# A change to a kernel

A Trainium2 kernel in raw Bass. Each change is traced through the code before it is run; then its result is given, and at the end why.

## The inputs

From the reference program:

~~~python
D_MODEL = 1024
BATCH = 1
SEQ = 256
DEPTH = 2
ATTN_HEADS = 8
ATTN_KV_HEADS = 2
ATTN_HEAD_DIM = D_MODEL // ATTN_HEADS
ATTN_WIDTH = ATTN_HEADS * ATTN_HEAD_DIM
ATTN_KV_WIDTH = ATTN_KV_HEADS * ATTN_HEAD_DIM
ATTN_ROT_DIM = ATTN_HEAD_DIM // 4
IDX_HEADS = 8
IDX_DIM = 64
IDX_ROT_DIM = IDX_DIM // 4
INDEX_TOPK = 256
Q_BLOCK = 128
ROPE_THETA = 500000.0
GDN_HEADS = 8
GDN_DK = 128
GDN_DV = 128
GDN_QK_WIDTH = GDN_HEADS * GDN_DK
GDN_WIDTH = GDN_HEADS * GDN_DV
GDN_QKV_WIDTH = 2 * GDN_QK_WIDTH + GDN_WIDTH
CONV_K = 4
CHUNK = 64
N_BRANCH = 2
NORM_EPS = 1e-6
IN_SPLITS = [
    ATTN_WIDTH,
    ATTN_KV_WIDTH,
    ATTN_KV_WIDTH,
    ATTN_WIDTH,
    IDX_HEADS * IDX_DIM,
    IDX_DIM,
    IDX_HEADS,
    GDN_QKV_WIDTH,
    GDN_WIDTH,
    GDN_HEADS,
    GDN_HEADS,
    N_BRANCH * D_MODEL,
]
IN_COLS = sum(IN_SPLITS)
IN_SPLIT_IDX = [sum(IN_SPLITS[:i + 1]) for i in range(len(IN_SPLITS) - 1)]
N_MIXERS = 4
HEADS_PER_GROUP = 4
NSA_HEADS = HEADS_PER_GROUP
def setup_inputs(seed=0):
    out = dict(first_inputs(seed))
    for name, value in second_inputs(seed + 1).items():
        if name != "x":
            out[name + "_2"] = value
    return out
def setup_inputs(seed=0):
    import zlib
    import numpy as np
    out = dict(_drawn_inputs(seed))
    spreads = {}
    factors = {'gdn_norm_gain': 2.714,
     'nsa_qk_gain_2': 4.113,
     'diff_qk_gain_2': 3.167,
     'gla_norm_2': 3.37,
     'hgrn_norm_2': 3.337,
     'ple_norm_2': 38.636,
     'diff_lambda_2': 4.219,
     'diff_norm_2': 5.619,
     'norm_ffn_2': 3.002}
    for name, (base, spread) in spreads.items():
        noise = np.random.default_rng([zlib.crc32(name.encode()), seed]).standard_normal(out[name].shape)
        drawn = base * np.exp(spread * noise) if base else spread * noise
        out[name] = __import__('jax').numpy.asarray(drawn.astype(out[name].dtype))
    for name, factor in factors.items():
        out[name] = (out[name] * factor).astype(out[name].dtype)
    return out
~~~

## The kernel

This version passes the check below. Parts that the changes do not touch are left out, as marked.

~~~python
import math
from contextlib import ExitStack
import numpy as np
import concourse.bass as bass
from concourse import mybir
P = 128
S = 256
T = S // P
D = 1024
KD = D // P
DEPTH = 2
F32 = mybir.dt.float32
# ... lines 13 to 29 left out
HD = 64
# ... lines 31 to 34 left out
NE = 8
# ... lines 36 to 49 left out
def blocks_kernel(nc, A, out):
    ctx = ExitStack()
    with ctx:
        sems = {}
        def sem(name):
            if name not in sems:
                sems[name] = ctx.enter_context(nc.semaphore(name))
            return sems[name]
        CHAINS = {
# ... lines 59 to 61 left out
            "gdn_by_scalar": ("gdn_ln", "gdn_eg", "gdn_osq", "gdn_oroot"),
# ... lines 63 to 68 stand in the diff
            "dsa_by_vector": ("dsa_kms", "dsa_roped"),
# ... lines 70 to 73 left out
        CHAINED = {name: (chain, i, len(names)) for chain, names in CHAINS.items() for i, name in enumerate(names)}
        def signal(name):
            return sem(CHAINED[name][0] if name in CHAINED else name)
        def reached(name, times):
            if name in CHAINED:
                _, i, n = CHAINED[name]
                return n * (times - 1) + i + 1
            return times
# ... lines 82 to 84 left out
        X = x_t[:, :].rearrange("p (t d) -> p t d", t=T)
        ht_t = sb("hT", KD * S)
        HT = ht_t[:, :].rearrange("p (k s) -> p k s", k=KD)
        xn_t = sb("xn", T * D)
        XN = xn_t[:, :].rearrange("p (t d) -> p t d", t=T)
        mix_t = sb("mix", T * D)
# ... lines 91 to 95 left out
        ONES = ones_t[:, :]
# ... lines 97 to 115 left out
        cols_t = sb("param_cols", 64 + 192)
# ... lines 117 to 136 left out
        LBC = rows(2 * 4)
# ... lines 138 to 148 left out
        XGAIN = MIX
# ... lines 150 to 152 left out
        POSF = small(T)
# ... lines 154 to 161 left out
        area = sb("area", AREA)
        def view(a, n):
            assert a + n <= AREA
            return area[:, a:a + n]
        psum = ctx.enter_context(nc.psum_tensor("psum", [P, 8, 512], F32))
        PS = psum[:, :, :]
# ... lines 168 to 173 left out
            def do(self, ins):
                self.n += 1
                ins.then_inc(self.own, 1)
                self.eng.wait_ge(self.own, self.n)
            def after(self, ins, name):
                told[name] = told.get(name, 0) + 1
                self.eng.wait_ge(signal(name), reached(name, told[name]))
# ... lines 181 to 184 left out
        TILES, LOADS = [], []
        def half_view(n, shape):
            k, w = shape
            r = slot_of(n)
            return ring[:, r * HALF:r * HALF + k * w].rearrange("p (k w) -> p k w", k=k)
        def kview(w):
            return w.rearrange("(k p) n -> p k n", p=P)
        def tile(group, w, c0, n, evac, nk=KD):
# ... lines 193 to 200 left out
            TILES.append(dict(group=group, n=n, c0=c0, evac=evac, first=first, halves=nk // per, per=per, nk=nk,
                              end=len(LOADS), bank=bank))
        def span(group, w, c0, c1, evac, nk=KD):
# ... lines 204 to 215 left out
        def pieced(group, w, pieces, narrow=None):
# ... lines 217 to 231 left out
        for L in range(DEPTH):
# ... lines 233 to 241 left out
        for L in range(DEPTH):
# ... lines 243 to 245 left out
            for q in range(4):
                src = A["nsa_cmp_w1_2"][L].rearrange("j (l d) n -> j d l n", d=HD)
# ... lines 248 to 279 left out
        def place(n):
# ... lines 281 to 292 left out
        def group(name, L):
            return [g for g, d in enumerate(TILES) if d["group"] == (name, L)]
        def evacuated(g):
            kind, (name, L) = TILES[g]["evac"], TILES[g]["group"]
            if name in ("out", "out2"):
                return "x_updated", {"out": (1, 3), "out2": (7, 13)}[name][L] + TILES[g]["c0"] // 512
            return "gemm_out_" + kind, sum(1 for d in TILES[:g + 1] if d["evac"] == kind and d["group"][0] not in ("out", "out2"))
        def acc(g):
            d = TILES[g]
            if d.get("narrow"):
                return PS[:, d["bank"], :].rearrange("p (t c) -> p t c", t=T)
            return PS[:, d["bank"]:d["bank"] + 2, :]
        def landed(eng, n):
            eng.wait_ge(sem(f"landed{slot_of(n)}"), LANDED[n])
        def used(n):
            return n + 1
        def gemm_begin(pe, g):
            before = [b for b in range(g) if TILES[b]["bank"] == TILES[g]["bank"]]
            if before:
                name, value = evacuated(before[-1])
                pe.wait_ge(sem(name), value)
        def gemm_steps(pe, gs, lhs, fresh=None, fine=False):
# ... lines 315 to 332 left out
                                last.then_inc(sem("weights_used"), 1)
# ... lines 334 to 373 left out
        def transposes(blocks, bank0):
            for b, block in enumerate(blocks):
                for t in range(T):
                    src = block(t)
# ... lines 378 to 383 left out
        def x_half(eng, n, half):
            if n == 0:
                eng.wait_ge(sem(("x_left_loaded", "x_right_loaded")[half]), 16)
            else:
                eng.wait_ge(sem("x_updated"), 2 * n - 1 + half)
# ... lines 389 to 392 left out
        def row_squares(eng, src, half, t, sums):
            c = slice(512 * half, 512 * half + 512)
            dst, into = XN[:, t, c], sums[:, 2 * half + t:2 * half + t + 1]
            if eng is nc.scalar:
                return nc.scalar.activation(dst, src[:, t, c], ACT.Square, accum_out=into)
            dst = view(2048, 512) if src is XGAIN else dst
# ... lines 399 to 405 stand in the diff
                x_half(s.eng, n, half)
                for t in range(T):
                    if (half, t) in squared_by_vector(n):
                        continue
# ... lines 410 to 416 left out
            if n < DEPTH:
                s.eng.wait_ge(sem("unscaled_used"), unscaled_used(n, SPREAD_AT) + 1)
                s.after(nc.scalar.activation(RSTDT, SCALES, ACT.Copy).then_inc(sem("norm_scales_out"), 1), "norm_scales_out")
# ... lines 420 to 434 left out
        def gained_residual_dve(s, name, L, n, gain):
            for half, g in enumerate(group(name, L)):
                d = TILES[g]
                s.eng.wait_ge(sem("weights_used"), used(d["end"] - 1))
# ... lines 439 to 482 left out
        def scaled_dve(s, L):
            s.eng.wait_ge(sem("norm_scales_out"), L + 1)
            for k in range(KD):
                if k < KD - 1:
                    s.eng.wait_ge(sem("unscaled_used"), unscaled_used(L, k))
                else:
                    s.eng.wait_ge(sem("weights_used"), used(TILES[group("ba", L)[0]]["end"] - 1))
                ins = nc.vector.tensor_tensor(HT[:, k, :], HT[:, k, :], RSTDT, ALU.mult).then_inc(sem("ht_ready"), 1)
# ... lines 491 to 520 left out
        def norm_pe(pe, n, half):
            if n == DEPTH + 1:
                pe.wait_ge(sem("xf_ready"), half + 1)
                src = XGAIN
            else:
                x_half(pe, n, half)
                src = X
# ... lines 528 to 535 left out
                keep_busy(3, 3)
        U = view(0, T * (QKV0)).rearrange("p (t c) -> p t c", t=T)
# ... lines 538 to 543 stand in the diff
                gemm_begin(pe, g)
                landed(pe, d["first"])
                w = half_view(d["first"], (KD, d["n"]))
                for k in range(KD):
                    pe.wait_ge(sem("ht_ready"), fresh_from(L) + k + 1)
                    for t in range(T):
                        last = nc.tensor.matmul(acc(g)[:, t, 0:d["n"]], ht_lhs(k, t), w[:, k, :], start=k == 0, stop=k == KD - 1)
                    last.then_inc(sem("unscaled_used" if k < KD - 1 else "weights_used"), 1)
                    if k == SPREAD_AT:
                        rstd_ready(pe, L)
                        for t in range(T):
                            last = nc.tensor.matmul(SCALES[:, t * P:(t + 1) * P], bc(RSTD[:, t:t + 1], [P, P]), IDENT,
                                                    start=True, stop=True)
# ... lines 557 to 569 stand in the diff
                    landed(pe, d["first"] + h)
                for j in range(4):
                    for k in range(KD):
# ... lines 573 to 575 left out
                        last = nc.tensor.matmul(
                            acc(g)[:, j // 2, (j % 2) * S:(j % 2) * S + S],
                            half_view(n, (4, 512))[:, k % 4, j * P:(j + 1) * P], HT[:, k, :],
# ... lines 579 to 586 stand in the diff
            pe.wait_ge(signal("gdn_g"), reached("gdn_g", L + 1))
            for c in range(2):
                nc.tensor.matmul(PS[:, 6, c * GH:c * GH + GH], UPPER, G3[:, c, :], start=True, stop=True)
            nc.tensor.matmul(PS[:, 6, 2 * GH:3 * GH], ONES, G3[:, 0, :], start=True, stop=True)\
# ... lines 591 to 594 left out
            sums(1)
            for _ in range(16):
                next(p1)
        def proj1_act(s, L, p1):
            def conv_silu(j):
                s.eng.wait_ge(sem("conv_done"), 6 * L + j + 1)
# ... lines 601 to 607 stand in the diff
                        .then_inc(sem("gdn_logs"), 1), "gdn_logs")
                s.after(nc.scalar.activation((SQ, RN)[hq], (SQ, RN)[hq], ACT.Exp, scale=-0.5)
                        .then_inc(sem("gdn_rsqrt"), 1), "gdn_rsqrt")
            for g in group("ba", L):
                s.eng.wait_ge(sem("weights_used"), used(TILES[g]["end"] - 1))
                for a, lo, hi, where in (BA_PARTS[1], BA_PARTS[2], BA_PARTS[0]):
                    for t in range(T):
                        dst = U[:, t, lo:hi] if where == "U" else P1B[:, t, D:W_P1B]
                        ins = nc.scalar.activation(dst, acc(g)[:, t, a:a + hi - lo], ACT.Copy, scale=RSTD[:, t:t + 1])
                        if (a, t) == (0, T - 1):
                            s.after(ins.then_inc(sem("gemm_out_act"), 1), "gemm_out_act")
                        else:
                            s.do(ins)
            for t in range(T):
# ... lines 622 to 624 left out
                    s.do(ins)
# ... lines 626 to 634 stand in the diff
                    s.eng.wait_ge(signal("dsa_kms"), reached("dsa_kms", L + 1))
# ... lines 636 to 666 left out
        def woven_act(s, names, L):
            for name in names:
                for i, g in enumerate(group(name, L)):
# ... lines 670 to 672 left out
                    s.eng.wait_ge(sem("weights_used"), used(d["end"] - 1))
# ... lines 674 to 686 left out
                    dst, lo, hi, f = parts[-1]
                    s.after(nc.scalar.activation(dst, acc(g)[:, :, lo - a:hi - a], f)
                            .then_inc(sem("gemm_out_act"), 1), "gemm_out_act")
                    yield
        def woven_dve(s, names, L):
            for name in names:
                for i, g in enumerate(group(name, L)):
                    for half in range(TILES[g]["halves"]):
# ... lines 695 to 698 left out
                        if name == "gate" and half == 1:
                            s.eng.wait_ge(sem("gemm_out_act"), evacuated(g)[1])
# ... lines 701 to 707 left out
        def rope_part(s, L, n):
            parts = {4: (0, 0), 5: (0, 1), 9: (1, 0), 10: (1, 1)}
            if n in parts:
# ... lines 711 to 713 left out
                s.eng.wait_ge(sem("gemm_out_act"), evacuated(group("p1", L)[3 * heads])[1])
# ... lines 715 to 727 left out
        def conv_dve(s, L, p1):
            def unit_length(hq):
# ... lines 730 to 740 stand in the diff
                if j == 2:
# ... lines 742 to 750 left out
                if j == 5:
# ... lines 752 to 757 left out
                    s.eng.wait_ge(sem("gdn_gc"), L + 1)
# ... lines 759 to 765 stand in the diff
                        if tap == 0:
                            ins = nc.vector.tensor_scalar(Y[:, c, :], XC[:, c, 0:S], w, None, ALU.mult)
                        else:
                            ins = nc.vector.scalar_tensor_tensor(Y[:, c, :], XC[:, c, tap:tap + S], w, Y[:, c, :],
# ... lines 770 to 772 left out
                        elif c == 4 * j + 3:
# ... lines 774 to 939 left out
        def gdn_act(s, L):
# ... lines 941 to 975 left out
            s.after(nc.scalar.activation(SQ, mix_t[:, :], ACT.Square).then_inc(signal("gdn_osq"), 1), "gdn_osq")
# ... lines 977 to 1167 left out
        def trig_tables(s_dve, s_act):
# ... lines 1169 to 1173 left out
            if s_dve:
# ... lines 1175 to 1178 left out
                for quarter, dst in ((0.0, SIN), (0.25, COS)):
                    s.do(nc.vector.tensor_scalar(T_K, T_ANG, 1 / (2 * math.pi), quarter, ALU.mult, ALU.add))
                    s.do(nc.vector.tensor_scalar(T_K, T_K, magic, None, ALU.add))
                    s.do(nc.vector.tensor_scalar(T_K, T_K, magic, None, ALU.subtract))
                    s.do(nc.vector.scalar_tensor_tensor(dst, T_K, -c1, T_ANG, ALU.mult, ALU.add))
                    s.do(nc.vector.scalar_tensor_tensor(dst, T_K, -c2, dst, ALU.mult, ALU.add))
                    s.do(nc.vector.scalar_tensor_tensor(dst, T_K, -c3, dst, ALU.mult, ALU.add))
# ... lines 1186 to 1195 stand in the diff
            heads = v.shape[2]
# ... lines 1197 to 1241 left out
        def dsa_act(s, L, n0):
            yield
            for i, (a, b) in enumerate(((0, 8), (8, 15))):
                s.eng.wait_ge(sem("dsa_transposed"), 2 * L + i + 1)
                s.after(nc.scalar.activation(TT[:, a:b, :], banks(4, 4).rearrange("p (b s) -> p b s", b=8)[:, 0:b - a, :],
                                             ACT.Copy).then_inc(sem("dsa_TT"), 1), "dsa_TT")
# ... lines 1248 to 1258 left out
        def dsa_pool(s, L):
            for t in range(T):
                s.eng.wait_ge(sem("dsa_index"), 2 * L + t + 1)
                v = ISC[:, 0:(t + 1) * P]
                s.after(nc.gpsimd.affine_select(out=v, in_=v, compare_op=ALU.is_ge, fill=NONCAUSAL, base=t * P,
                                                pattern=[[-1, (t + 1) * P]], channel_multiplier=1)
# ... lines 1265 to 1306 left out
        def mix_pe(pe, name, L, k, n=None, rest=()):
# ... lines 1308 to 1318 left out
                last.then_inc(sem("weights_used"), 1)
# ... lines 1320 to 1339 left out
        def residual_dve(s, name, L, n, gain):
            gs = group(name, L)
            for i, g in enumerate(gs):
                d = TILES[g]
                s.eng.wait_ge(sem("weights_used"), used(d["end"] - 1))
                xs = X[:, :, d["c0"]:d["c0"] + d["n"]]
                s.after(nc.vector.tensor_tensor(xs, xs, acc(g)[:, :, 0:d["n"]], ALU.add).then_inc(sem("x_updated"), 1), "x_updated")
# ... lines 1347 to 1371 left out
        LBM, LBE, LBS = small(2), small(4), small(2)
# ... lines 1373 to 1379 left out
        def u_pe(pe, L, fresh):
            gs = group("u", L)
# ... lines 1382 to 1385 left out
            pe.wait_ge(sem("gemm_out_act"), evacuated(gs[0])[1])
# ... lines 1387 to 1397 left out
            pe.wait_ge(sem("gemm_out_act"), evacuated(gs[1])[1])
# ... lines 1399 to 1404 left out
            pe.wait_ge(sem("gemm_out_act"), evacuated(gs[2])[1])
# ... lines 1406 to 1408 left out
        def u_out(s, g):
            d = TILES[g]
            s.eng.wait_ge(sem("weights_used"), used(d["end"] - 1))
            c = 0
            for a, b in d["pieces"]:
                for t in range(T):
                    ins = nc.scalar.activation(U2[:, t, a:b], acc(g)[:, t, c:c + b - a], ACT.Copy, scale=RSTD[:, t:t + 1])
                    if (c + b - a, t) == (d["n"], T - 1):
                        s.after(ins.then_inc(sem("gemm_out_act"), 1), "gemm_out_act")
# ... lines 1418 to 1420 left out
        def u_act(s, L):
            gs = group("u", L)
# ... lines 1423 to 1443 left out
            s.after(nc.scalar.activation(TT[:, 4, :], PS[:, 4, 0:S], ACT.Copy).then_inc(sem("m_TT"), 1), "m_TT")
# ... lines 1445 to 1447 left out
        def u_dve(s, L):
# ... lines 1449 to 1457 left out
            for i in range(2):
                lb, one = LBC[:, 4 * i + L:4 * i + L + 1], LBC[:, 4 * i + 2 + L:4 * i + 3 + L]
# ... lines 1460 to 1470 left out
            s.eng.wait_ge(sem("gemm_out_act"), evacuated(group("u", L)[-1])[1])
# ... lines 1472 to 1485 left out
                            last.then_inc(sem("weights_used"), 1)
# ... lines 1487 to 1561 left out
                        last.then_inc(sem("weights_used"), 1)
# ... lines 1563 to 1602 left out
            s.eng.wait_ge(sem("weights_used"), used(CMPW[L] + 3))
# ... lines 1604 to 1766 left out
                            pe.wait_ge(sem("gemm_out_act"), evacuated(group("fill", L)[3])[1])
# ... lines 1768 to 1864 left out
        def heads_dve(s, L):
# ... lines 1866 to 1870 left out
            for i, (c, g) in enumerate(((KS0, 6), (KW0, 8))):
                src = bc(U2[:, :, c:c + HD].unsqueeze(2), [P, T, 2, HD])
# ... lines 1873 to 1906 left out
        def sums(s, f):
            for t in range(T):
                ins = nc.vector.tensor_tensor_scan(BSUM[f][:, t * P:(t + 1) * P], ONES,
                                                   LOGF[:, f, t * P:(t + 1) * P], 0.0, ALU.mult, ALU.add)
                if (f, t) == (2, 1):
                    s.after(ins.then_inc(sem("hg_sums"), 1), "hg_sums")
                else:
                    s.do(ins)
# ... lines 1915 to 1969 left out
                    pe.wait_ge(sem("gemm_out_act"), evacuated(group("fill", L)[2])[1])
# ... lines 1971 to 2089 left out
        WSUM = [[view(a + 1024 * i, 1024).rearrange("p (k c) -> p k c", k=4) for i in range(4)] for a in (9216, 14728)]
        HSUM = [view(18824 + 512 * i, 512).rearrange("p (k s) -> p k s", k=4) for i in range(4)]
        FPART = [[view(20872 + 768 * i + 256 * j, 256).rearrange("p (j s) -> p j s", j=2) for j in range(3)] for i in range(2)]
        IN0, IN1, TOK0, TOK1 = slice(0, 256), slice(256, 512), slice(0, P), slice(P, S)
# ... lines 2094 to 2105 left out
        def ffn_pe(pe, L, n):
            gs = group("ffn", L)
# ... lines 2108 to 2124 left out
                            last.then_inc(sem("weights_used"), 1)
# ... lines 2126 to 2139 left out
            def seven(i):
                g = gs[i]
                d = TILES[g]
                lo, hi = ffn_halves(g)
                s1, s2, s3, s4 = WSUM[i % 2]
                t1, t2, t3, t4 = HSUM
# ... lines 2146 to 2157 left out
                product(b, s4, HSC[:, 4:8, TOK1]).then_inc(sem("weights_used"), 1)
                pe.wait_ge(sem("ffn_by_vector"), read_by_vector(i, 2))
                product(c, hi[:, :, IN1], t4).then_inc(sem("weights_used"), 1)
# ... lines 2161 to 2177 left out
                down(i, 1).then_inc(sem("weights_used"), 1)
# ... lines 2179 to 2184 left out
            down(12, 1).then_inc(sem("weights_used"), 1)
            norm_pe(pe, n + 1, 0)
            down(13, 1).then_inc(sem("weights_used"), 1)
            pe.wait_ge(sem("ple_pT"), L + 1)
            ple_unit(pe, L, 0, 0, 7).then_inc(sem("ple_unit"), 1)
        def ffn_act(s, L, n):
            gs = group("ffn", L)
# ... lines 2192 to 2205 left out
        def ffn_dve(s, L, n, gain):
            gs = group("ffn", L)
# ... lines 2208 to 2211 left out
            def sums(i):
                if i > 3:
                    s.eng.wait_ge(sem("weights_used"), used(TILES[gs[i - 2]]["first"]))
                for h in range(2):
                    landed(s.eng, TILES[gs[i]]["first"] + h)
                lo, hi = ffn_halves(gs[i])
                s1, s2, s3, s4 = WSUM[i % 2]
                s.do(add(s1, lo[:, :, IN1], hi[:, :, IN1], ALU.add))
                s.do(add(s2, s1, lo[:, :, IN0], ALU.subtract))
                s.do(add(s3, lo[:, :, IN0], lo[:, :, IN1], ALU.subtract))
                s.after(add(s4, hi[:, :, IN0], s2, ALU.subtract).then_inc(sem("ffn_by_vector"), 1), "ffn_by_vector")
# ... lines 2223 to 2235 left out
                s.eng.wait_ge(sem("weights_used"), used(TILES[gs[i]]["first"]))
                s.do(add(out[:, 0:2, TOK1], b, three, ALU.add))
                s.eng.wait_ge(sem("weights_used"), used(TILES[gs[i]]["end"] - 1))
# ... lines 2239 to 2241 left out
            t1, t2, t3, t4 = HSUM
# ... lines 2243 to 2246 left out
            s.eng.wait_ge(sem("weights_used"), used(TILES[gs[0]]["end"] - 1))
# ... lines 2248 to 2252 left out
            s.eng.wait_ge(sem("weights_used"), used(TILES[gs[1]]["end"] - 1))
# ... lines 2254 to 2269 left out
                    s.eng.wait_ge(sem("weights_used"), used(DOWN[L] + 13))
# ... lines 2271 to 2288 left out
        def ple_unit(pe, L, i, t, bank, c=0, w=512):
# ... lines 2290 to 2299 left out
                ple_unit(pe, L, 0, 1, 3).then_inc(sem("weights_used"), 1)
# ... lines 2301 to 2304 left out
                ple_unit(pe, L, 1, 1, 7).then_inc(sem("weights_used"), 1)
# ... lines 2306 to 2315 left out
                        last = nc.tensor.matmul(PS[:, 2 + t, :], ht_lhs(k, t), half_view(d["first"] + k // 4, (4, 512))[:, k % 4, :],
                                                start=k == 0, stop=k == KD - 1)
                        if t == 1 and k % 4 == 3:
                            last.then_inc(sem("weights_used"), 1)
# ... lines 2320 to 2326 left out
                s.eng.wait_ge(sem("weights_used"), used(TILES[group("pp", L)[0]]["first"]))
# ... lines 2328 to 2331 left out
            s.eng.wait_ge(sem("weights_used"), used(TILES[g0]["end"] - 1))
# ... lines 2333 to 2336 left out
                        .then_inc(sem("gemm_out_act"), 1), "gemm_out_act")
            gate(g0, 0)
            if L == 0:
                s.eng.wait_ge(sem("weights_used"), used(TILES[g1]["end"] - 1))
# ... lines 2341 to 2344 left out
                s.eng.wait_ge(sem("weights_used"), used(TILES[g1]["end"] - 1))
                s.after(nc.scalar.activation(SGP[:, 1, 512:1024], PS[:, 3, :], ACT.Sigmoid, scale=RSTD[:, 1:2]).then_inc(sem("ple_out_act"), 1), "ple_out_act")
        def ple_dve(s, L):
            def add(x, tmp, gate, product, name):
                s.do(nc.vector.tensor_tensor(tmp, gate, product, ALU.mult))
                s.after(nc.vector.tensor_tensor(x, x, tmp, ALU.add).then_inc(sem(name), 1), name)
            g0, g1 = group("pg", L)
            s.eng.wait_ge(sem("gemm_out_act"), evacuated(g0)[1])
# ... lines 2353 to 2355 left out
                s.eng.wait_ge(sem("gemm_out_act"), evacuated(g1)[1])
# ... lines 2357 to 2359 left out
                s.eng.wait_ge(sem("weights_used"), used(TILES[group("pp", L)[1]]["first"]))
# ... lines 2361 to 2412 left out
                eng.wait_ge(sem("weights_used"), e * PER_EXPERT + (MOE0 + j))
            else:
                eng.wait_ge(sem("o_used"), e * PER_EXPERT + (j + (r - 1) * NE * PER_EXPERT))
        PASS = dict(placed=1, weighed=1, placedT=2, PWT=2, PWE=NE + 1, YE=3 * NE + 3, YT=NE + 1, gather=NE + 1, XG=NE + 1,
                    scatter=2 * NE + 2, added=2 * NE + 2, gate=NE, up=NE, sg=2 * NE, h=2 * NE,
                    HT=2 * NE, down=2 * NE)
# ... lines 2419 to 2508 left out
        def used_up(ins, r, loads=1):
            ins.then_inc(sem(("weights_used", "o_used", "o_used")[r]), loads)
# ... lines 2511 to 2635 left out
            ple_unit(pe, 1, 0, 1, 0).then_inc(sem("weights_used"), 1)
# ... lines 2637 to 2693 left out
        def rows_act(act, r, e):
            for b in range(BLOCKS):
# ... lines 2696 to 2699 left out
                nc.scalar.activation(YE[:, b, :], PS[:, b, 0:256], ACT.Copy).then_inc(ms("YE"), 1)
        def first_act(s):
# ... lines 2702 to 2719 left out
            s.after(nc.scalar.activation(PR[:, 0, 0:512], PS[:, 3, :], ACT.Copy).then_inc(sem("ple_out_act"), 1), "ple_out_act")
            root_table(s)
            count = busiest(act)
            act.wait_ge(sem("weights_used"), used(MOE1))
            s.after(nc.scalar.activation(PR[:, 1, 0:512], PS[:, 0, :], ACT.Copy).then_inc(sem("ple_out_act"), 1), "ple_out_act")
            return count
        def pass_act(s, r):
            act = s.eng
            for half in range(2):
                act.wait_ge(ms("placedT"), half + 1 + past("placedT", r))
                bank = 2 + 2 * half
                nc.scalar.activation(PWT[0:CAP, 4 * half:4 * half + 4],
                                     PS[0:CAP, bank:bank + 2, :].rearrange("p b c -> p (b c)")
                                     .rearrange("p (e s) -> p e s", e=NE // 2), ACT.Copy).then_inc(ms("PWT"), 1)
# ... lines 2734 to 2742 left out
        def inner_dve(dve, r, e, p):
# ... lines 2744 to 2750 left out
            nc.vector.transpose(HET[:, p].rearrange("p b n -> p (b n)"), HE[:, p].rearrange("p b n -> p (b n)")).then_inc(ms("HT"), 1)
# ... lines 2752 to 2761 left out
            def add(g, t, bank=6):
                dve.wait_ge(ms("scatter"), 2 * g + t + 1)
                nc.vector.tensor_tensor(X[:, t, :], X[:, t, :], banks(bank, 2), ALU.add).then_inc(ms("added"), 1)
# ... lines 2765 to 2798 left out
            def add(e, t):
                dve.wait_ge(ms("scatter"), scattered("scatter", r, e, t + 1))
                nc.vector.tensor_tensor(X[:, t, :], X[:, t, :], banks(6, 2), ALU.add).then_inc(ms("added"), 1)
# ... lines 2802 to 2818 left out
        def pass_loads(sp, r):
            with sp.Fori(0, NE) as e:
                for j in range(PER_EXPERT):
# ... lines 2822 to 2826 left out
                    for dst, src in expert_parts(e, j):
                        sp.dma_start(dst, src).then_inc(sem(landing(j)), 16)
            sp.wait_ge(ms("scatter"), scattered("scatter", r, NE, 2))
        def overflow(eng, body, count=None):
# ... lines 2831 to 2850 left out
        for L in range(DEPTH):
# ... lines 2852 to 2859 left out
        def load_params(eng, a, b):
            for dst, src in OTHERS[a:b]:
                eng.dma_start(dst, src, allow_slow_non_contiguous=True).then_inc(sem("params"), 16)
        N_COLS, N_PARAMS = 4 + DEPTH, len(OTHERS)
        assert N_PARAMS <= 32
        def setup_pool(s):
            g = nc.gpsimd
            def triangle(dst, fill_where_not, base, step, cm, op=ALU.is_ge):
                s.do(g.affine_select(out=dst, in_=dst, compare_op=op, fill=fill_where_not, base=base,
# ... lines 2869 to 2876 stand in the diff
                s.do(g.memset(FREQ[:, i:i + 1], float(np.float32(500000.0) ** np.float32(-2 * i / ROT))))
# ... lines 2878 to 2908 left out
            for t in range(T):
# ... lines 2910 to 2912 left out
                triangle(COK[:, t, :], 0.0, t * P - CMP_L + 1, [[-CMP_S, 32]], 1)
# ... lines 2914 to 2920 stand in the diff
            for L in range(DEPTH):
                last = nc.tensor.transpose(PS[:, 0, 64 + 96 * L:160 + 96 * L], PSTAGE[0:96, 1 + L, :],
                                           IDENT[0:96, 0:96])
# ... lines 2924 to 2933 stand in the diff
                s.do(nc.vector.tensor_tensor(LAMP.rearrange("p (a d) -> p a d", a=2), lam[:, :, 0, :], lam[:, :, 1, :],
                                             ALU.mult))
# ... lines 2936 to 2942 stand in the diff
            for L in range(DEPTH):
                s.do(nc.vector.tensor_tensor(LAMC[:, L:L + 1], LAMS[:, 2 * L:2 * L + 1], LAMS[:, 2 * L + 1:2 * L + 2], ALU.subtract))
                s.do(nc.vector.tensor_scalar(LAMC[:, L:L + 1], LAMC[:, L:L + 1], -1.0, -lam_init(L), ALU.mult, ALU.add))
                row = slice(L * HD, (L + 1) * HD)
# ... lines 2947 to 2949 left out
            s.do(nc.vector.tensor_tensor(LBS, LBE[:, 0:2], LBE[:, 2:4], ALU.add))
            s.do(nc.vector.reciprocal(LBS, LBS))
            s.do(nc.vector.memset(lb[:, :, 0], 0.0))
            s.do(nc.vector.tensor_tensor(lb[:, :, 1], LBE[:, 2:4], LBS, ALU.mult))
            s.do(nc.vector.tensor_scalar(lb[:, :, 2:4], lb[:, :, 0:2], -1.0, 1.0, ALU.mult, ALU.add))
# ... lines 2955 to 2961 stand in the diff
        block = ctx.enter_context(nc.Block())
        @block.sync
        def _(sp):
            for half, name in enumerate(("x_left_loaded", "x_right_loaded")):
                c = slice(512 * half, 512 * half + 512)
                sp.dma_start(X[:, :, c], A["x"].rearrange("b (t p) d -> p (b t) d", p=P)[:, :, c]).then_inc(sem(name), 16)
            for n, load in enumerate(LOADS):
                if load is None:
                    if freed_before(n):
                        sp.wait_ge(sem("weights_used"), freed_before(n))
# ... lines 2972 to 2974 left out
                    for dst, src in expert_parts(e, j):
                        sp.dma_start(dst, src).then_inc(sem(landing(j)), 16)
# ... lines 2977 to 2979 left out
                    sp.wait_ge(sem("weights_used"), freed_before(n))
                for j, src in parts:
# ... lines 2982 to 2986 left out
                    sp.dma_start(dst, src).then_inc(sem(f"landed{slot_of(n)}"), 16)
                if n == MOE1:
                    overflow(sp, lambda: (sp.wait_ge(sem("weights_used"), used(MOE1)), pass_loads(sp, 1), pass_loads(sp, 2)))
            rows_out = out.rearrange("b (t p) d -> p (b t) d", p=P)
            for i, (t0, t1, c0, c1) in enumerate(((0, 2, 0, 512), (0, 1, 512, 1024), (1, 2, 512, 768), (1, 2, 768, 1024))):
                sp.wait_ge(sem("out_ready"), i + 1)
                sp.dma_start(rows_out[:, t0:t1, c0:c1], X[:, t0:t1, c0:c1]).then_inc(sem("out_written"), 16)
            sp.wait_ge(sem("out_written"), 64)
        @block.gpsimd
        def _(pool):
# ... lines 2997 to 3002 stand in the diff
            pool.dma_start(RFINAL, A["final_gain"].partition_broadcast(P)).then_inc(sem("final_gain"), 16)
# ... lines 3004 to 3104 left out
                n += 1
                ple_dve(s, L)
# ... lines 3107 to 3113 stand in the diff
                norm_rest_pe(pe, n)
                n += 1
# ... lines 3116 to 3168 left out
~~~

## The check

Each version is built for the chip and then run in the instruction-level simulator with its race detector on. The run must end, and the outputs must be finite and agree with the reference within bounds. A version can fail by a data race, a semaphore race, a deadlock, NaN or inf, wrong values, a read of memory that it has not written, or a refusal by the build. The simulator fills memory that was never written with NaN and refuses most reads of bytes that still belong to an earlier tile.

## Change 1, to the kernel above

~~~diff
--- before.py
+++ after.py
@@ -63,6 +63,8 @@
             "gdn_by_vector": ("gdn_xx", "gdn_g", "gdn_gc_out", "gdn_oms"),
             "m_by_scalar": ("gla_ln", "hg_sig", "hg_ln", "m_squares", "m_roots", "m_squares_diff", "m_roots_diff", "m_osq_early", "m_oroot_early", "m_osq_late", "m_oroot_late"),
             "m_by_vector": ("gla_zb", "hg_f", "m_means", "m_normed", "m_means_diff", "m_normed_diff", "m_oms_early", "m_oms_late"),
+            "setup_by_pool": ("ident_ready", "ones_ready", "consts_ready"),
+            "setup_by_vector": ("cols_ready", "setup_sums", "angles"),
             "norm_by_scalar": ("norm_sums", "norm_roots"),
             "norm_by_vector": ("norm_means", "norm_rstd"),
             "dsa_by_scalar": ("dsa_ksq", "dsa_kroot"),
@@ -399,7 +401,7 @@
             return nc.vector.scalar_tensor_tensor(dst, src[:, t, c], 1.0, src[:, t, c], ALU.mult, ALU.mult, accum_out=into)
         def norm_act(s, n):
             if n == 0:
-                s.eng.wait_ge(sem("ones_ready"), 1)
+                s.eng.wait_ge(signal("ones_ready"), reached("ones_ready", 1))
             if n != 8:
                 root_table(s)
             for half in range(2):
@@ -538,6 +540,92 @@
         P1B = view(6288, T * W_P1B).rearrange("p (t c) -> p t c", t=T)
         Y = view(8368, CT * S).rearrange("p (c s) -> p c s", c=CT)
         XC = view(14512, CT * (S + 3)).rearrange("p (c s) -> p c s", c=CT)
+        QSUM = [[view(a, 1024).rearrange("p (k c) -> p k c", k=4) for a in (0, 1024, 3144, 4168)],
+                [v.rearrange("p (k c) -> p k c", k=4)
+                 for v in (mix_t[:, 0:1024], mix_t[:, 1024:2048], view(6288, 1024), view(7328, 1024))]]
+        QTOK = [view(a, 512).rearrange("p (k s) -> p k s", k=4) for a in (20728, 21240, 21752, 2048)]
+        QKEPT, QBOTH, QTHREE = [view(a, 256).rearrange("p (j s) -> p j s", j=2) for a in (22264, 5192, 5448)]
+        IN0, IN1, TOK0, TOK1 = slice(0, 256), slice(256, 512), slice(0, P), slice(P, S)
+        def quarter_operands(g):
+            return [half_view(TILES[g]["first"] + h, (4, 512)) for h in range(2)]
+        def quarter_sums(s, eng, g, sums, name):
+            lo, hi = quarter_operands(g)
+            s1, s2, s3, s4 = sums
+            s.do(eng.tensor_tensor(s1, lo[:, :, IN1], hi[:, :, IN1], ALU.add))
+            s.do(eng.tensor_tensor(s2, s1, lo[:, :, IN0], ALU.subtract))
+            s.do(eng.tensor_tensor(s3, lo[:, :, IN0], lo[:, :, IN1], ALU.subtract))
+            s.after(eng.tensor_tensor(s4, hi[:, :, IN0], s2, ALU.subtract).then_inc(sem(name), 1), name)
+        def quarter_product(out, w, h):
+            for j in range(2):
+                for k in range(4):
+                    last = nc.tensor.matmul(out[:, j, :], w[:, k, j * P:(j + 1) * P], h[:, k, :], start=k == 0, stop=k == 3)
+            return last
+        def qkv_bank(i, place):
+            return PS[:, (2 + 7 * (i - 1) + place) % 4, 0:256].rearrange("p (j s) -> p j s", j=2)
+        def qkv_read(L, i, n):
+            return 31 * L + 1 + 6 * (i - 1) + n
+        def qkv_seven(pe, L, i):
+            g = group("qkv", L)[i]
+            d = TILES[g]
+            lo, hi = quarter_operands(g)
+            s1, s2, s3, s4 = QSUM[i % 2]
+            t1, t2, t3, t4 = QTOK
+            order = ((lo[:, :, IN0], HT[:, 0:4, TOK0]), (s2, t2), (s1, t1), (s3, t3), (hi[:, :, IN0], HT[:, 4:8, TOK0]),
+                     (s4, HT[:, 4:8, TOK1]), (hi[:, :, IN1], t4))
+            gemm_begin(pe, g)
+            for h in range(2):
+                landed(pe, d["first"] + h)
+            for place, (w, h) in enumerate(order):
+                if place == 1:
+                    pe.wait_ge(sem("qkv_sums"), 5 * L + i)
+                if place == 2 and i == 1:
+                    pe.wait_ge(sem("gemm_out_act"), evacuated(group("qkv", L)[0])[1])
+                if place < 4:
+                    pe.wait_ge(sem("qkv_by_vector"), qkv_read(L, i - 1, 3 + place) if i > 1 else 31 * L + 1)
+                elif place == 4:
+                    pe.wait_ge(sem("gemm_out_act"), evacuated(g)[1])
+                else:
+                    pe.wait_ge(sem("qkv_by_vector"), qkv_read(L, i, place - 4))
+                quarter_product(qkv_bank(i, place), w, h).then_inc(sem("weights_used" if place > 4 else "qkv_product"), 1)
+        def qkv_pool(s, L):
+            if L:
+                x_half(s.eng, L, 1)
+            else:
+                s.eng.wait_ge(sem("param_cols_T"), 1)
+            for i in range(1, 6):
+                gs = group("qkv", L)
+                if i > 2:
+                    s.eng.wait_ge(sem("weights_used"), used(TILES[gs[i - 2]]["first"]))
+                for h in range(2):
+                    landed(s.eng, TILES[gs[i]]["first"] + h)
+                quarter_sums(s, nc.gpsimd, gs[i], QSUM[i % 2], "qkv_sums")
+        def qkv_token_sums(s):
+            t1, t2, t3, t4 = QTOK
+            s.do(nc.vector.tensor_tensor(t1, HT[:, 0:4, TOK1], HT[:, 0:4, TOK0], ALU.subtract))
+            s.do(nc.vector.tensor_tensor(t2, HT[:, 4:8, TOK1], t1, ALU.subtract))
+            s.do(nc.vector.tensor_tensor(t3, HT[:, 4:8, TOK1], HT[:, 0:4, TOK1], ALU.subtract))
+            s.after(nc.vector.tensor_tensor(t4, HT[:, 4:8, TOK0], t2, ALU.subtract).then_inc(sem("qkv_by_vector"), 1), "qkv_by_vector")
+        def qkv_quarters(s, L, i):
+            g = group("qkv", L)[i]
+            out = XC[:, 4 * i:4 * i + 4, 3:3 + S]
+            add = nc.vector.tensor_tensor
+            def told_read(ins):
+                s.after(ins.then_inc(sem("qkv_by_vector"), 1), "qkv_by_vector")
+            first = 25 * L + 5 * (i - 1)
+            s.eng.wait_ge(sem("gemm_out_act"), evacuated(g)[1])
+            s.eng.wait_ge(sem("qkv_product"), first + 2)
+            told_read(add(QBOTH, qkv_bank(i, 1), QKEPT, ALU.add))
+            s.eng.wait_ge(sem("qkv_product"), first + 3)
+            told_read(add(QTHREE, qkv_bank(i, 2), QBOTH, ALU.add))
+            s.eng.wait_ge(sem("qkv_product"), first + 4)
+            s.do(add(QBOTH, qkv_bank(i, 3), QBOTH, ALU.add))
+            told_read(add(out[:, 2:4, TOK1], qkv_bank(i, 3), QTHREE, ALU.add))
+            s.eng.wait_ge(sem("qkv_product"), first + 5)
+            told_read(add(out[:, 0:2, TOK0], qkv_bank(i, 4), QKEPT, ALU.add))
+            s.eng.wait_ge(sem("weights_used"), used(TILES[g]["first"]))
+            told_read(add(out[:, 0:2, TOK1], qkv_bank(i, 5), QTHREE, ALU.add))
+            s.eng.wait_ge(sem("weights_used"), used(TILES[g]["end"] - 1))
+            told_read(add(out[:, 2:4, TOK0], qkv_bank(i, 6), QBOTH, ALU.add))
         def proj1_pe(pe, L, p1):
             for g in group("ba", L):
                 d = TILES[g]
@@ -557,13 +645,18 @@
                         last.then_inc(sem("unscaled_used"), 1)
             def sums(hq):
                 if L + hq == 0:
-                    pe.wait_ge(sem("consts_ready"), 1)
+                    pe.wait_ge(signal("consts_ready"), reached("consts_ready", 1))
                 pe.wait_ge(sem("gdn_squares"), 2 * L + hq + 1)
                 for b in range(4):
                     last = nc.tensor.matmul(PS[:, 4 + b, :], ONES, (SQ, RN)[hq][:, 512 * b:512 * b + 512],
                                             start=True, stop=True)
                 last.then_inc(sem("gdn_sums"), 1)
             for i, g in enumerate(group("qkv", L)):
+                if i:
+                    qkv_seven(pe, L, i)
+                    if i == 3:
+                        sums(0)
+                    continue
                 d = TILES[g]
                 gemm_begin(pe, g)
                 for h in range(2):
@@ -579,8 +672,7 @@
                             start=k == 0, stop=k == KD - 1)
                         if j == 3 and k % 4 == 3:
                             last.then_inc(sem("weights_used"), 1)
-                if i == 3:
-                    sums(0)
+            pe.wait_ge(sem("qkv_by_vector"), qkv_read(L, 5, 6))
             for _ in range(8):
                 next(p1)
             pe.wait_ge(sem("gdn_logs"), 2 * L + 1)
@@ -601,7 +693,7 @@
                 s.do(nc.scalar.activation(Y[:, 4 * j:4 * j + 4, :], Y[:, 4 * j:4 * j + 4, :], ACT.Silu))
             def rsqrt(hq):
                 if L + hq == 0:
-                    s.eng.wait_ge(sem("consts_ready"), 1)
+                    s.eng.wait_ge(signal("consts_ready"), reached("consts_ready", 1))
                 s.eng.wait_ge(sem("gdn_sums"), 2 * L + hq + 1)
                 scale, eps = (float(DK), EPSK) if hq == 0 else (1.0, EPS1)
                 s.after(nc.scalar.activation((SQ, RN)[hq], banks(4, 4), ACT.Ln, bias=eps, scale=scale)
@@ -626,9 +718,15 @@
                 else:
                     s.after(ins.then_inc(signal("dsa_ksq"), 1), "dsa_ksq")
             for j, g in enumerate(group("qkv", L)):
-                s.eng.wait_ge(sem("weights_used"), used(TILES[g]["end"] - 1))
-                src = acc(g).rearrange("p b (j s) -> p (b j) s", j=2)
-                s.after(nc.scalar.activation(XC[:, 4 * j:4 * j + 4, 3:3 + S], src, ACT.Copy).then_inc(sem("gemm_out_act"), 1), "gemm_out_act")
+                if j:
+                    s.eng.wait_ge(sem("qkv_product"), 25 * L + 5 * (j - 1) + 1)
+                    if j > 1:
+                        s.eng.wait_ge(sem("qkv_by_vector"), qkv_read(L, j - 1, 4))
+                    dst, src = QKEPT, qkv_bank(j, 0)
+                else:
+                    s.eng.wait_ge(sem("weights_used"), used(TILES[g]["end"] - 1))
+                    dst, src = XC[:, 0:4, 3:3 + S], acc(g).rearrange("p b (j s) -> p (b j) s", j=2)
+                s.after(nc.scalar.activation(dst, src, ACT.Copy).then_inc(sem("gemm_out_act"), 1), "gemm_out_act")
                 if L == 0 and j < 4:
                     load_params(s.eng, 8 * j, 8 * j + 8)
                 if j == 1:
@@ -730,11 +828,14 @@
                 s.eng.wait_ge(sem("gdn_rsqrt"), 2 * L + hq + 1)
                 q = Y[:, GH * hq:GH * hq + GH, :].rearrange("p c s -> p (c s)")
                 s.after(nc.vector.tensor_tensor(q, q, (SQ, RN)[hq], ALU.mult).then_inc(sem("gdn_unit"), 1), "gdn_unit")
+            qkv_token_sums(s)
             s.do(nc.vector.memset(XC[:, :, 0:3], 0.0))
             ki = U[:, :, KI0:KI0 + IDX_D]
             s.eng.wait_ge(signal("dsa_ksq"), reached("dsa_ksq", L + 1))
             s.after(nc.vector.tensor_scalar(KSS, KSS, 1.0 / IDX_D, EPS, ALU.mult, ALU.add).then_inc(signal("dsa_kms"), 1), "dsa_kms")
             for j, g in enumerate(group("qkv", L)):
+                if j:
+                    qkv_quarters(s, L, j)
                 if L == 0 and j == 4:
                     setup_dve(s)
                     trig_tables(s, None)
@@ -759,7 +860,8 @@
                     s.do(nc.vector.tensor_copy(GC, PS[:, 6, 0:3 * GH]))
                     s.after(nc.vector.tensor_tensor(GC[:, 2 * GH:], GC[:, 2 * GH:], GC[:, 0:GH], ALU.subtract)
                             .then_inc(signal("gdn_gc_out"), 1), "gdn_gc_out")
-                s.eng.wait_ge(sem("gemm_out_act"), evacuated(g)[1])
+                if j == 0:
+                    s.eng.wait_ge(sem("gemm_out_act"), evacuated(g)[1])
                 for tap in range(CONV):
                     for c in range(4 * j, 4 * j + 4):
                         w = TAPS[:, L, tap, c:c + 1]
@@ -1186,10 +1288,10 @@
                     if quarter:
                         s.do(nc.vector.tensor_scalar(dst, dst, math.pi / 2, None, ALU.add))
                     s.do(nc.vector.tensor_scalar(dst, dst, 3.1415925, -3.1415925, ALU.min, ALU.max))
-                s.after(nc.vector.tensor_copy(POSF, POSF).then_inc(sem("angles"), 1), "angles")
+                s.after(nc.vector.tensor_copy(POSF, POSF).then_inc(signal("angles"), 1), "angles")
             else:
                 s = s_act
-                s.eng.wait_ge(sem("angles"), 1)
+                s.eng.wait_ge(signal("angles"), reached("angles", 1))
                 s.do(nc.scalar.activation(SIN, SIN, ACT.Sin))
                 s.after(nc.scalar.activation(COS, COS, ACT.Sin).then_inc(sem("tables"), 1), "tables")
         def rope(s, v, half, f0, tmp, t):
@@ -2869,8 +2971,8 @@
                                      pattern=step, channel_multiplier=cm))
             s.do(g.memset(IDENT, 0.0))
             s.after(g.affine_select(out=IDENT, in_=IDENT, compare_op=ALU.not_equal, fill=1.0, base=0,
-                                   pattern=[[-1, P]], channel_multiplier=1).then_inc(sem("ident_ready"), 1), "ident_ready")
-            s.after(g.memset(ONES, 1.0).then_inc(sem("ones_ready"), 1), "ones_ready")
+                                   pattern=[[-1, P]], channel_multiplier=1).then_inc(signal("ident_ready"), 1), "ident_ready")
+            s.after(g.memset(ONES, 1.0).then_inc(signal("ones_ready"), 1), "ones_ready")
             s.do(g.memset(EPS1, EPS))
             s.do(g.memset(EPSK, EPS * DK))
             for i in range(ROT // 2):
@@ -2914,7 +3016,7 @@
                 s.do(g.memset(CBIAS[:, t, :], 0.0))
                 triangle(CBIAS[:, t, :], NEG, t * P - CMP_L + 1, [[-CMP_S, 32]], 1)
             s.after(g.iota(iota_t[:, :], pattern=[[1, P]], base=0, channel_multiplier=0,
-                          allow_small_or_imprecise_dtypes=True).then_inc(sem("consts_ready"), 1), "consts_ready")
+                          allow_small_or_imprecise_dtypes=True).then_inc(signal("consts_ready"), 1), "consts_ready")
         def setup_pe(pe):
             pe.wait_ge(sem("col_params"), 16 * N_COLS)
             nc.tensor.transpose(PS[:, 0, 0:64], PSTAGE[0:64, 0, :], IDENT[0:64, 0:64])
@@ -2924,10 +3026,10 @@
             last.then_inc(sem("param_cols_T"), 1)
         def setup_cols(s):
             s.eng.wait_ge(sem("param_cols_T"), 1)
-            s.after(nc.vector.tensor_copy(cols_t[:, :], PS[:, 0, 0:256]).then_inc(sem("cols_ready"), 1), "cols_ready")
+            s.after(nc.vector.tensor_copy(cols_t[:, :], PS[:, 0, 0:256]).then_inc(signal("cols_ready"), 1), "cols_ready")
         def setup_dve(s):
             s.eng.wait_ge(sem("params"), 16 * N_PARAMS)
-            s.eng.wait_ge(sem("consts_ready"), 1)
+            s.eng.wait_ge(signal("consts_ready"), reached("consts_ready", 1))
             lb = LBC.rearrange("p (i k) -> p i k", i=2)
             for L in range(DEPTH):
                 lam = R_LAM[:, L * P:(L + 1) * P].rearrange("p (a b d) -> p a b d", a=2, b=2)
@@ -2936,7 +3038,7 @@
                 s.do(nc.vector.tensor_reduce(LAMS[:, 2 * L:2 * L + 2], LAMP.rearrange("p (a d) -> p a d", a=2), AX.X, ALU.add))
             s.do(nc.vector.tensor_tensor(LBM, lb[:, :, 0], lb[:, :, 1], ALU.max))
             s.do(nc.vector.tensor_tensor(LBE[:, 0:2], lb[:, :, 0], LBM, ALU.subtract))
-            s.after(nc.vector.tensor_tensor(LBE[:, 2:4], lb[:, :, 1], LBM, ALU.subtract).then_inc(sem("setup_sums"), 1), "setup_sums")
+            s.after(nc.vector.tensor_tensor(LBE[:, 2:4], lb[:, :, 1], LBM, ALU.subtract).then_inc(signal("setup_sums"), 1), "setup_sums")
         def setup_rest_dve(s):
             lb = LBC.rearrange("p (i k) -> p i k", i=2)
             s.eng.wait_ge(sem("setup_exps"), 1)
@@ -2955,7 +3057,7 @@
         def setup_act(s):
             s.eng.wait_ge(sem("params"), 16 * N_PARAMS)
             s.do(nc.scalar.activation(R_EA, R_EA, ACT.Exp))
-            s.eng.wait_ge(sem("setup_sums"), 1)
+            s.eng.wait_ge(signal("setup_sums"), reached("setup_sums", 1))
             s.do(nc.scalar.activation(LAMS, LAMS, ACT.Exp))
             s.after(nc.scalar.activation(LBE, LBE, ACT.Exp).then_inc(sem("setup_exps"), 1), "setup_exps")
         RFINAL = view(0, D)
@@ -2997,6 +3099,7 @@
             s = Steps(pool, "pool")
             setup_pool(s)
             for L in range(DEPTH):
+                qkv_pool(s, L)
                 gdn_pool(s, L)
                 dsa_pool(s, L)
             pool.wait_ge(sem("mix_ready"), 2 * DEPTH)
@@ -3107,7 +3210,7 @@
         @block.tensor
         def _(pe):
             n = at_n = 0
-            pe.wait_ge(sem("ident_ready"), 1)
+            pe.wait_ge(signal("ident_ready"), reached("ident_ready", 1))
             keep_busy(3, 4)
             norm_pe(pe, n, 0)
             for L in range(DEPTH):
~~~

### Trace

1. Hunks in order.
- CHAINS gains `setup_by_pool` (ident, ones, consts) and `setup_by_vector` (cols, setup_sums, angles).
- `norm_act` waits through `signal`/`reached`.
- New views QSUM, QTOK, QKEPT, QBOTH and QTHREE over `area` and `mix_t`; new helpers; semaphores `qkv_sums`, `qkv_by_vector`, `qkv_product`; PSUM banks 0 to 3.
- `proj1_pe`: qkv tiles 1 to 5 use `qkv_seven`; one wait precedes p1.
- `proj1_act`: tiles 1 to 5 copy one product to QKEPT.
- `conv_dve`: token sums, then `qkv_quarters`; the evacuation wait remains for j == 0.
- Setup signals are renamed; Pool gains `qkv_pool`; PE waits for the renamed ident.

2. Chains. `reached(name, 1)` gives ident 1, ones 2, consts 3. `setup_pool` issues IDENT, ONES, then the iota, each through `s.after`, so values climb 1, 2, 3. On Vector the values are cols 1, sums 2, angles 3; j == 4 calls `setup_dve(s)` and then `trig_tables(s, None)`, while `setup_cols` has its call left out. The printed waiters were all converted. A waiter on `cols_ready` on another engine is not visible. Four names' semaphores are saved against three new ones, so the semaphore budget does not grow.

3. Is the seven-product algebra right? Let A11 = lo IN0, A12 = hi IN0, A21 = lo IN1, A22 = hi IN1 (transposed by matmul), and B11, B12, B21, B22 the HT quarters. s1 = A21+A22, s2 = s1-A11, s3 = A11-A21, s4 = A12-s2. t1 = B12-B11, t2 = B22-t1, t3 = B22-B12, t4 = B21-t2. Products: 0 A11B11, 1 s2t2, 2 s1t1, 3 s3t3, 4 A12B21, 5 s4B22, 6 A22t4. QBOTH becomes 0+1; QTHREE adds 2; QBOTH then adds 3. C22 = 3+QTHREE; C11 = 4+0; C12 = 5+QTHREE; C21 = 6+QBOTH. This is Winograd's form with t4's sign flipped and added, so it holds. Each `out` slice matches its quadrant.

4. Counts. `qkv_by_vector` per layer is 1 for the token sums plus 5 times 6, which is 31. `qkv_product` rises at places 0 to 4, 5 per tile and 25 per layer. Places 5 and 6 raise `weights_used`, two per tile for two halves, matching `used(first)` and `used(end-1)`. `qkv_sums` gives 5L+i. All agree.

5. Banks. (2+7(i-1)+place)%4: i=1 gives 2,3,0,1,2,3,0; i=2 gives 1,2,3,0,1,2,3; i=5 starts at 2 and ends at 0. The rotation is continuous, so each product reuses the bank of four products earlier. For i>1 and place 0, that is place 3 of i-1, read at count 3; place 3 pairs with the previous place 6 and count 6. Place 4 pairs with place 0, covered by `gemm_out_act`; place 5 pairs with place 1, count 1; place 6 with place 2, count 2. Bank 3's double read at place 3 increments only on its second reader. No two engines meet in one bank, which the Trainium skill's PSUM page makes an error.

6. The first rotation: i=1 writes banks 2 and 3, guarded by `gemm_begin`, and bank 0 at place 2 after tile 0's evacuation. That requires tile 0 on banks 0 and 1. Bank assignment is in left-out lines; the printed waits are consistent with it. The last: `qkv_read(L, 5, 6)` precedes p1, so p1 cannot overwrite an unread bank.

7. SBUF placement. P1B at 6288 has row width (8368-6288)/2 = 1040; QSUM[1]'s last two views are 6288..7312 and 7328..8352, so columns D onward, written by the ba copies, are spared. U's row is 3144; QSUM[0] takes columns 0..2048 of both rows, QTOK[3] takes 2048..2560 of row 0, QBOTH and QTHREE the same columns of row 1. The key indices at 3072 and beyond are untouched. XC ends at 14512+24*259 = 20728, where QTOK starts; QKEPT ends at 22520. FPART already reaches 22408. AREA, SQ, RN and the trig scratch are placed in left-out lines.

8. Can p1's evacuation overwrite QSUM or QTOK while in use? p1's matmuls follow all seven-products on PE, and the skill states matmuls complete in program order. Evacuation waits on those matmuls, so the later write is ordered. QBOTH and QTHREE readers are covered by the added wait before p1.

9. Reuse inside the loop. QSUM[i%2] for i=3 waits `used(first)` of tile 1, raised at place 5, after every use of s1 to s4. QKEPT for j>1 waits read 4 of j-1, its last reader. The ring half cannot be refilled before `weights_used` at places 5 and 6, and place 1 has already waited for Pool's sums over both halves. In layer 1, Pool waits `x_half(L, 1)`, value 2, that is both halves of layer 0's output, after which `mix_t` and U are spent. In layer 0 `param_cols_T` orders Pool after the PE transposes of PSTAGE.

10. Is HT complete before `qkv_token_sums`? The writer is Vector itself in `scaled_dve`, and the skill's VectorE page says same-engine read-after-write needs a wait. That function's completion step follows `ins =` in left-out lines; nothing printed shows it missing. PE only reads HT meanwhile.

11. Could the engines wait in a circle? For i=2: PE place 0 needs Vector's read 3 of i=1, which needs product 4 of i=1; that was issued earlier. Place 4 needs Act's copy, which needs place 0 and read 4 of i=1. Vector's quarters need Act's copy and then products in order; PE place 5 needs read 1, whose inputs are places 0 and 1. Every edge points backward. PE's `sums(0)` follows tile 3 as before, so Act's later copies stand where they stood. Vector now stops at the top of j, where tile 5 precedes the `gdn_gc` wait, and PE reaches that matmul only after quarters of tile 5; acyclic. The placement of `unit_length(0)` is left out; PE asks for `gdn_g` only after eight p1 steps, which suits a late call.

12. Operands. Pool reads and writes SBUF only, float32 `tensor_tensor` with two inputs, legal. Each Vector add has one PSUM input, the other SBUF, within the skill's limit of one. Each product is 256 fp32 in one bank, under 512; its two j parts are contiguous groups run one after the other, so a `start` in j=1 clears no bits that a pending accumulation needs.

13. Weighing: counts, algebra, bank rotation and buffer reuse all close. The riskiest new access is the reuse of a PSUM bank after four products, closed by `pe.wait_ge(sem("qkv_by_vector"), qkv_read(L, i - 1, 3 + place) ...)`. What stays open is only in left-out placements, chiefly scratch above 20728 and `mix_t` during the projection. The forecast is a pass.

Verdict before the run: it passes the check (chance of passing: 73 in 100).

### Result

The version passed the check. It also gave the right result on a Trainium2 chip.

## Why change 1 passed

A near version failed with a data race:

~~~text
RaceCondition: Single-core race (core 0)
WRITE(area) without proper synchronization with prior op READ(area) which is PE instruction #25, but this WRITE is only synchronized with PE instructions through #0.
Prior Instruction I-8408 :  PE Matmult out=[dt.float32@psum_set+64:[[4096, 128], [1, 96]]] in=[dt.float32@ident_set:[[128, 96], [1, 96]], dt.float32@area_set+128:[[22720, 96], [1, 128]]] start_tensor_calc=True stop_tensor_calc=True is_transpose=True tile_size=(128, 128) tile_position=(0, 0) 
[cut]
~~~

From that version to this one:

~~~diff
--- before.py
+++ after.py
@@ -591,4 +591,6 @@
             if L:
                 x_half(s.eng, L, 1)
+            else:
+                s.eng.wait_ge(sem("param_cols_T"), 1)
             for i in range(1, 6):
                 gs = group("qkv", L)
~~~

The easiest place to break is the new Pool scratch laid over start-up staging. The near version's message shows a PE transpose reading `area_set+128`, 96 partitions by 128 columns, into `psum_set+64`. That matches the `L == 0` transpose of `PSTAGE[0:96, 1 + L, :]`, so the staging lies at the start of `area`.

`QSUM[0]` puts s1 on columns 0 to 1023, which covers 128 to 255. Pool first writes it at `i == 2`, and `if i > 2` gives that trip no `weights_used` wait. The views of `QSUM[1]` used at `i == 1` lie in `mix_t` and from 6288 up. The unnamed write is therefore likely the s1 sum of `i == 2`. Without the added branch it was ordered with PE only "through #0".

This version adds `s.eng.wait_ge(sem("param_cols_T"), 1)` in layer 0. `last.then_inc(sem("param_cols_T"), 1)` stands after the transposes, and the TensorE skill page states that matmuls complete in program order, so all staging reads are done by then. Layer 1 waits `x_half(s.eng, L, 1)`, value 2. The deciding rule, seen in the message, is that a write must be ordered after earlier reads of the same bytes, whichever engine made them.

The trace in hindsight. Step 5's "Bank 3's double read" is a slip for `qkv_bank(i, 3)`, which is bank 3 only at `i == 3`. Step 9 decided the case: "In layer 0 `param_cols_T` orders Pool after the PE transposes of PSTAGE" is the line the near version lacked, although step 13 ranked PSUM bank reuse as riskier. The algebra, the 31, 25 and 2 counts per layer or tile, and the four-bank rotation recount correctly. The message gives a row of 22720, so QKEPT's end at 22520 fits. Steps 2, 6, 7, 10 and 11 leaned on left-out lines: the setup calls, tile 0's banks, SQ, RN and the trig scratch, the end of `scaled_dve`, and the placement of `unit_length(0)`. The pass settles these doubts for the simulator's checks, and the chip run gave the right result.

To carry over. When a change gives an engine new scratch inside a shared buffer, find every earlier user of those columns, start-up staging read by another engine included, and name the wait that orders the first write on the first trips, where loop-reuse waits do not yet apply.
